# A change to a kernel

A Trainium2 kernel in raw Bass. Each change is traced through the code before it is run; then its result is given, and at the end why.

## The inputs

From the reference program:

~~~python
D_MODEL = 1024
BATCH = 1
SEQ = 512
DEPTH = 2
N_MIXERS = 2
HEAD_DIM = 64
SWA_Q_HEADS = D_MODEL // HEAD_DIM
SWA_KV_HEADS = SWA_Q_HEADS // 4
SWA_GROUP = SWA_Q_HEADS // SWA_KV_HEADS
SWA_WINDOW = 128
FOX_HEADS = D_MODEL // HEAD_DIM
BLOCK = 128
ROPE_THETA = 500000.0
ROT_DIM = HEAD_DIM // 4
N_EXPERTS = 16
N_GROUPS = 4
EXPERTS_PER_GROUP = N_EXPERTS // N_GROUPS
TOP_K = 2
D_EXPERT = D_MODEL // 4
ALPHA = (2.0 * DEPTH) ** 0.25
BETA = (8.0 * DEPTH) ** -0.25
LN_EPS = 1e-5
NEG = -1e30
N_SWA_LAYERS = (DEPTH + 1) // 2
N_FOX_LAYERS = DEPTH // 2
SWA_IN = (SWA_Q_HEADS + 2 * SWA_KV_HEADS) * HEAD_DIM
FOX_IN = 3 * FOX_HEADS * HEAD_DIM + FOX_HEADS
kernel_name = "hybrid_swa_sink_fox_deepnorm_group_moe"
_drawn_inputs = setup_inputs
def setup_inputs(seed: int = 0) -> dict:
    key = jax.random.key(seed)
    ks = jax.random.split(key, 20)
    f32 = jnp.float32
    nrm = lambda k, shape, s: jax.random.normal(k, shape, f32) * s
    qk_cols_swa = (SWA_Q_HEADS + SWA_KV_HEADS) * HEAD_DIM
    v_cols_swa = SWA_KV_HEADS * HEAD_DIM
    swa_w_in = jnp.concatenate([
        nrm(ks[1], (N_SWA_LAYERS, D_MODEL, qk_cols_swa), D_MODEL ** -0.5),
        nrm(ks[2], (N_SWA_LAYERS, D_MODEL, v_cols_swa), D_MODEL ** -0.5 * BETA)], axis=-1)
    fox_hd = FOX_HEADS * HEAD_DIM
    fox_w_in = jnp.concatenate([
        nrm(ks[5], (N_FOX_LAYERS, D_MODEL, 2 * fox_hd), D_MODEL ** -0.5),
        nrm(ks[6], (N_FOX_LAYERS, D_MODEL, fox_hd), D_MODEL ** -0.5 * BETA),
        nrm(ks[7], (N_FOX_LAYERS, D_MODEL, FOX_HEADS), 0.5 * D_MODEL ** -0.5)], axis=-1)
    return {
        "x": jax.random.normal(ks[0], (BATCH, SEQ, D_MODEL), f32),
        "ln_gain": 1.0 + nrm(ks[3], (DEPTH, 2, D_MODEL), 0.02),
        "ln_bias": nrm(ks[4], (DEPTH, 2, D_MODEL), 0.02),
        "swa_w_in": swa_w_in,
        "swa_sinks": nrm(ks[8], (N_SWA_LAYERS, SWA_Q_HEADS), 0.5),
        "swa_w_o": nrm(ks[9], (N_SWA_LAYERS, SWA_Q_HEADS * HEAD_DIM, D_MODEL), (SWA_Q_HEADS * HEAD_DIM) ** -0.5 * BETA),
        "fox_w_in": fox_w_in,
        "fox_b_f": jax.random.uniform(ks[10], (N_FOX_LAYERS, FOX_HEADS), f32, 1.0, 6.0),
        "fox_w_o": nrm(ks[11], (N_FOX_LAYERS, fox_hd, D_MODEL), fox_hd ** -0.5 * BETA),
        "w_router": nrm(ks[12], (D_MODEL, N_EXPERTS), D_MODEL ** -0.5),
        "b_router": nrm(ks[13], (N_EXPERTS,), 0.01),
        "w_gate": nrm(ks[14], (DEPTH, N_EXPERTS, D_MODEL, D_EXPERT), D_MODEL ** -0.5),
        "w_up": nrm(ks[15], (DEPTH, N_EXPERTS, D_MODEL, D_EXPERT), D_MODEL ** -0.5),
        "w_down": nrm(ks[16], (DEPTH, N_EXPERTS, D_EXPERT, D_MODEL), D_EXPERT ** -0.5 * BETA),
    }
def setup_inputs(seed=0):
    import zlib
    import numpy as np
    out = dict(_drawn_inputs(seed))
    spreads = {}
    factors = {'swa_sinks': 7.719}
    for name, (base, spread) in spreads.items():
        noise = np.random.default_rng([zlib.crc32(name.encode()), seed]).standard_normal(out[name].shape)
        drawn = base * np.exp(spread * noise) if base else spread * noise
        out[name] = __import__('jax').numpy.asarray(drawn.astype(out[name].dtype))
    for name, factor in factors.items():
        out[name] = (out[name] * factor).astype(out[name].dtype)
    return out
~~~

## The kernel

This version passes the check below. Parts that the changes do not touch are left out, as marked.

~~~python
import concourse.bass as bass
from concourse import mybir
from contextlib import ExitStack
P = 128
SEQ, D = 512, 1024
HD = 64
NH = D // HD
NKV = NH // 4
WINDOW = 128
NT = SEQ // P
KC = D // P
BLK = 512
NE, NG, TOPK = 16, 4, 2
EPG = NE // NG
F = D // 4
FC = F // P
ROT = HD // 4
DEPTH = 2
ALPHA = (2.0 * DEPTH) ** 0.25
LN_EPS = 1e-5
SCALE = HD ** -0.5
NEG = -1e30
CAP = 96
OVF = (SEQ * TOPK - 1) // CAP
SLOTS = (NE + OVF) * CAP
PAIRS = NH // 2
UNITS = NH * NT
RING = 4
SLOT_WORDS = KC * BLK + FC * D
IN_BLOCKS = (3, 6)
OUT_BLOCKS = 2
IN_USE = (0, IN_BLOCKS[0] + OUT_BLOCKS + NE)
OUT_USE = tuple(IN_USE[l] + IN_BLOCKS[l] for l in range(DEPTH))
IN_ORDER = ((0, 1, 2), (4, 5, 0, 1, 2, 3))
EXP_USE = tuple(OUT_USE[l] + OUT_BLOCKS for l in range(DEPTH))
def trunk(nc, x, ln_gain, ln_bias, swa_w_in, swa_sinks, swa_w_o, fox_w_in, fox_b_f, fox_w_o,
          w_router, b_router, w_gate, w_up, w_down, rope, out):
    fp32, fp32r, bf16, i32, u32 = mybir.dt.float32, mybir.dt.float32r, mybir.dt.bfloat16, mybir.dt.int32, mybir.dt.uint32
    ALU = mybir.AluOpType
    ACT = mybir.ActivationFunctionType
    X = mybir.AxisListType.X
    ctx = ExitStack()
    with ctx:
        def sb(name, shape, dt=fp32):
            return ctx.enter_context(nc.sbuf_tensor(name, shape, dt))
        base = -(-nc.sbuf_base // 32) * 32
        xres = sb("xres", [P, NT, D])
        xT = sb("xT", [P, KC, SEQ])
        ring = sb("ring", [P, RING, SLOT_WORDS])
        lnp = sb("lnp", [P, 2, D])
        ident = sb("ident", [P, P])
        before = sb("before", [P, P])
        ones = sb("ones", [P, P])
        before_b = sb("before_b", [P, P], bf16)
        ones_b = sb("ones_b", [P, P], bf16)
        asn_b = sb("asn_b", [P, NT * NE], bf16)
# ... lines 57 to 62 left out
        wf = sb("wf", [P, KC, NH])
# ... lines 64 to 74 left out
        pos = sb("pos", [P, NT, 2], u32)
        ovf_id = sb("ovf_id", [1, OVF + 1], i32)
        arena_at = -(-nc.sbuf_base // 32) * 32
        arena = sb("arena", [P, 15700])
        def area(at, n, pattern=None, **kw):
            a = arena[:, at:at + n]
            return a.rearrange(pattern, **kw) if pattern else a
        QT = area(0, PAIRS * SEQ, "p (h t) -> p h t", h=PAIRS)
        KT = area(4096, PAIRS * SEQ, "p (h t) -> p h t", h=PAIRS)
        V = area(8192, NT * D, "p (t n) -> p t n", t=NT)
# ... lines 85 to 87 left out
        tok = area(6144, 2 * BLK, "p (b n) -> p b n", b=2)
        V0 = area(7168, NT * F, "p (t n) -> p t n", t=NT)
        zeros = area(14352, D)
        cb = lnp[:, :, :].rearrange("p b (h n) -> p b h n", h=2)
        fz = area(12288, 4 * SEQ, "p (k n) -> p k n", k=4)
        def small(at, *shape):
            n = 1
            for s in shape:
                n *= s
            a = area(at, n)
            if len(shape) == 2:
                return a.rearrange("p (a b) -> p a b", a=shape[0])
            if len(shape) == 3:
                return a.rearrange("p (a b c) -> p a b c", a=shape[0], b=shape[1])
            return a
# ... lines 103 to 120 left out
        hsb = area(6656, 2 * F, "p (b n) -> p b n", b=2)
        hT = area(7168, 2 * FC * CAP, "p (b c n) -> p b c n", b=2, c=FC)
        ysb = area(7680, 2 * D, "p (b n) -> p b n", b=2)
        gy = area(9728, 4 * D, "p (b k n) -> p b k n", b=2, k=2)
        xT_at = base + 4 * NT * D
        ring_at = xT_at + 4 * KC * SEQ
        attn_high = nc.alloc_sbuf_tensor_at("attn_high", [P, KC, SEQ], fp32r, offset=xT_at)
        attn_low = nc.alloc_sbuf_tensor_at("attn_low", [P, KC, SEQ], fp32r, offset=arena_at)
        def behind_block(name, slot, shape):
            return nc.alloc_sbuf_tensor_at(name, shape, fp32r, offset=ring_at + 4 * (slot * SLOT_WORDS + KC * BLK))
        xlow = nc.alloc_sbuf_tensor_at("xlow", [P, KC, SEQ], fp32r, offset=xT_at)
        xhigh = [behind_block(f"xhigh{i}", 2 + i, [P, KC // 2, SEQ]) for i in range(2)]
        x0_high = nc.alloc_sbuf_tensor_at("x0_high", [P, KC, SEQ], fp32r, offset=arena_at + 4 * 8192)
        halves = [behind_block(f"high{i}", i, [P, KC // 2, BLK]) for i in range(RING)]
        lows = [nc.alloc_sbuf_tensor_at(f"low{i}", [P, KC, BLK], fp32r, offset=ring_at + 4 * i * SLOT_WORDS) for i in range(RING)]
        def split(use, pair, c):
            return slot_in(use)[:, c, :], halves[2 * pair + c // 4][:, c % 4, :], lows[use % RING][:, c, :]
        wsplit = [behind_block(f"wsplit{i}", i, [P, 2, KC, P]) for i in range(2)]
        bank = [ctx.enter_context(nc.psum_tensor(f"bank{i}", [P, 512], fp32)) for i in range(8)]
        xs = nc.dram_tensor("xs", [SLOTS, D], fp32).ap()
        ys = nc.dram_tensor("ys", [SLOTS, D], fp32).ap()
        cd = nc.dram_tensor("cd", [NH, SEQ], fp32).ap()
# ... lines 143 to 145 left out
        def S(name):
            if name not in sems:
                sems[name] = ctx.enter_context(nc.semaphore(name))
            return sems[name]
        def chain(eng, name):
            n = [0]
            def link(ins):
                n[0] += 1
                ins.then_inc(S(name), 1)
                eng.wait_ge(S(name), n[0])
            return link
        def slot_in(k):
            return ring[:, k % RING, 0:KC * BLK].rearrange("p (c n) -> p c n", c=KC)
        def slot_down(k):
            return ring[:, k % RING, KC * BLK:SLOT_WORDS].rearrange("p (c n) -> p c n", c=FC)
        def weights_here(eng, k, more=0):
            eng.wait_ge(S(f"w_loaded{k % RING}"), ring_count(k) + more)
        def n_dmas(k):
            return 3 if any(EXP_USE[l] <= k < EXP_USE[l] + NE for l in range(DEPTH)) else 1
        def ring_count(k):
            return 16 * sum(n_dmas(j) for j in range(k % RING, k + 1, RING))
        OV_STEPS = 11
        UNIT = [(hp, n, half) for hp in range(PAIRS) for n in (3, 0, 2, 1) for half in range(2)]
        GROUPS = (IN_BLOCKS[0] * NT, 4 * 4 + 2 * NT)
        def s_bank(u):
            return bank[(0, 1, 2, 7)[u % 4]]
        block = ctx.enter_context(nc.Block())
        @block.sync
        def _(eng):
            def load_x(t):
                eng.dma_start(xres[:, t, :], x[0, t * P:(t + 1) * P, :]).then_inc(S(f"x_in{t}"), 16)
            load_x(0)
            def wait_used(k):
                l = 0 if k < IN_USE[1] else 1
                if k < OUT_USE[l]:
                    j = k - IN_USE[l]
                    eng.wait_ge(S(f"proj_done{l}"), 4 * (j + 1) if l == 0 else max(2 * NT, 4 * (j + 1)))
                elif k < EXP_USE[l]:
                    eng.wait_ge(S(f"wo_done{l}"), OUT_BLOCKS * (NT - 1) + k - OUT_USE[l] + 1)
                else:
                    eng.wait_ge(S(f"y_done{l}"), k - EXP_USE[l] + 1)
            def load_block(k, src):
                if k >= RING:
                    wait_used(k - RING)
                eng.dma_start(slot_in(k), src.rearrange("(c p) n -> p c n", p=P)).then_inc(S(f"w_loaded{k % RING}"), 16)
            def load_expert(s, w, e, sem):
                load_gate_up(s, w, e, sem)
                load_down(s, w, e, sem)
            def load_gate_up(s, w, e, sem):
                gu = slot_in(s)
                eng.dma_start(gu[:, :, 0:F], w_gate[w, e].rearrange("(c p) f -> p c f", p=P)).then_inc(sem, 16)
                eng.dma_start(gu[:, :, F:2 * F], w_up[w, e].rearrange("(c p) f -> p c f", p=P)).then_inc(sem, 16)
            def load_down(s, w, e, sem):
                eng.dma_start(slot_down(s), w_down[w, e].rearrange("(c p) n -> p c n", p=P)).then_inc(sem, 16)
# ... lines 200 to 250 left out
        def _(eng):
            link = chain(eng, "pool_step")
            link(eng.memset(ident[:, :], 0.0))
            eng.affine_select(out=ident[:, :], in_=ident[:, :], compare_op=ALU.not_equal, fill=1.0,
                              base=0, pattern=[[-1, P]], channel_multiplier=1).then_inc(S("ident"), 1)
            eng.wait_ge(S("ident"), 1)
            link(eng.memset(ones[:, :], 1.0))
            link(eng.affine_select(out=before[:, :], in_=ones[:, :], compare_op=ALU.is_ge, fill=0.0,
                                   base=-1, pattern=[[1, P]], channel_multiplier=-1))
            link(eng.memset(band[:, :, :], 0.0))
            link(eng.memset(causal_b[:, :], 0.0))
# ... lines 262 to 268 left out
            link(eng.iota(jo[:, :], [[1, OVF]], base=0, channel_multiplier=0, allow_small_or_imprecise_dtypes=True))
            link(eng.iota(places[:, :], [[1, CAP]], base=0, channel_multiplier=0, allow_small_or_imprecise_dtypes=True))
            link(eng.memset(mhalf[:, :], -0.5))
            link(eng.tensor_copy(before_b[:, :], before[:, :]))
            link(eng.tensor_copy(ones_b[:, :], ones[:, :]))
            link(eng.tensor_copy(ident_b[:, :], ident[:, :]))
            link(eng.tensor_copy(causal_b[:, SEQ - P:SEQ], band[:, 1, :]))
            eng.memset(zeros, 0.0).then_inc(S("consts"), 1)
# ... lines 277 to 284 left out
            def load_norm(l, w):
                eng.dma_start(lnp[:, 0, :], ln_gain[l, w].partition_broadcast(P)).then_inc(S("ln_in"), 16)
                eng.dma_start(lnp[:, 1, :], ln_bias[l, w].partition_broadcast(P)).then_inc(S("ln_in"), 16)
# ... lines 288 to 297 left out
            def load_bias(hp):
                eng.dma_start(cb[:, hp % 2, :, :], cd[2 * hp:2 * hp + 2].partition_broadcast(P)).then_inc(S(f"cb_in{hp % 2}"), 16)
# ... lines 300 to 332 left out
                def gather(t):
                    if t >= 2:
                        eng.wait_ge(S(f"mixed{l}"), t - 1)
                    for k in range(TOPK):
                        eng.indirect_dma_start(gy[:, t % 2, k, :], None, ys,
                                               bass.IndirectOffsetOnAxis(ap=pos[:, t, k:k + 1], axis=0)).then_inc(S(f"gy_in{l}{t % 2}"), 16)
# ... lines 339 to 342 left out
        def _(eng):
            def turn_x(t, a):
                if a == "in":
                    eng.wait_ge(S(f"x_in{t}"), 16)
                else:
                    eng.wait_ge(S(f"x_ready{a}"), t + 1)
                if t >= 1:
                    eng.wait_ge(S(f"xt_act{a}"), t)
                    eng.wait_ge(S(f"xt_dve{a}"), t)
                for c in range(KC):
                    mm = eng.transpose(bank[3 + c // 4][:, (c % 4) * P:(c % 4 + 1) * P],
                                       xres[:, t, c * P:(c + 1) * P], ident[:, :])
                mm.then_inc(S(f"xt_done{a}"), 1)
            eng.wait_ge(S("ident"), 1)
            turn_x(0, "in")
            for l in range(DEPTH):
                def xT_here(a, t):
                    eng.wait_ge(S(f"xt_act{a}"), t + 1)
                    eng.wait_ge(S(f"xt_dve{a}"), t + 1)
                def three(out, ah, al, wh, wl, c):
                    eng.matmul(out, ah, wh, start=(c == 0), stop=False)
                    eng.matmul(out, ah, wl, start=False, stop=False)
                    return eng.matmul(out, al, wh, start=False, stop=(c == KC - 1))
                def project(k, lhs, rhs, use):
                    if k >= 2:
                        eng.wait_ge(S(f"proj_free{l}{k % 2}"), k // 2)
                    weights_here(eng, use)
                    for c in range(KC):
                        mm = eng.matmul(bank[k % 2][:, :], lhs(c), rhs(c), start=(c == 0), stop=(c == KC - 1))
                    mm.then_inc(S(f"proj_done{l}"), 1)
                if l == 0:
                    def turn_heads(k):
                        eng.wait_ge(S("roped"), k + 1)
                        if k >= 2:
                            eng.wait_ge(S("qkT_free"), k - 1)
                        for i in range(4):
                            mm = eng.transpose(bank[5 + k % 2][:, i * P:(i + 1) * P], tok[:, k % 2, i * P:(i + 1) * P], ident[:, :])
                        mm.then_inc(S("qkT_done"), 1)
                    for j in range(IN_BLOCKS[0]):
                        for t in range(NT):
# ... lines 383 to 386 left out
                            for c in range(KC):
# ... lines 388 to 393 left out
                                mm = three(bank[k % 2][:, :], x0_high[:, c, cols], xlow[:, c, cols], wh, wl, c)
                            mm.then_inc(S(f"proj_done{l}"), 1)
                            if k >= 1:
                                turn_heads(k - 1)
                    turn_heads(GROUPS[0] - 1)
                    eng.wait_ge(S("qkT_free"), GROUPS[0])
                else:
                    turn_x(0, "01")
                    for t in range(NT):
                        xT_here("01", t)
                        for b in range(2):
                            if b == 1 and t + 1 < NT:
                                turn_x(t + 1, "01")
                            w = slot_in(IN_USE[1] + b)
                            project(2 * t + b, lambda c: xT[:, c, t * P:(t + 1) * P], lambda c: w[:, c, :], IN_USE[1] + b)
                        if t == 0:
                            eng.wait_ge(S("const_in"), 96)
                        for c in range(KC):
                            mm = eng.matmul(bank[7][0:NH, t * P:(t + 1) * P], wf[:, c, :], xT[:, c, t * P:(t + 1) * P],
                                            start=(c == 0), stop=(c == KC - 1))
                        mm.then_inc(S("forget"), 1)
                    eng.wait_ge(S("x_high"), NT)
                    eng.wait_ge(S("x_low"), NT)
                    for g in range(4 * 4):
                        k = 2 * NT + g
                        eng.wait_ge(S(f"proj_free{l}{k % 2}"), k // 2)
                        eng.wait_ge(S("w_high"), g + 1)
                        eng.wait_ge(S("w_low"), g + 1)
                        for c in range(KC):
                            xh, xl = xhigh[c // 4][:, c % 4, :], xlow[:, c, :]
                            wh, wl = wsplit[g % 2][:, 0, c, :], wsplit[g % 2][:, 1, c, :]
                            mm = three(bank[k % 2][:, :], wh, wl, xh, xl, c)
                        mm.then_inc(S(f"proj_done{l}"), 1)
                    for b in range(2):
                        eng.wait_ge(S(f"proj_free{l}{b}"), GROUPS[1] // 2)
                def keys(n):
                    return (max(n - 1, 0), n + 1) if l == 0 else (0, n + 1)
# ... lines 431 to 474 left out
                def route(t):
                    xT_here(f"{l}0", t)
                    if t == 0:
                        eng.wait_ge(S("const_in"), 96)
                    for c in range(KC):
                        mm = eng.matmul(bank[7][:, t * NE:(t + 1) * NE], xT[:, c, t * P:(t + 1) * P], wr[:, c, :],
                                        start=(c == 0), stop=(c == KC - 1))
                    mm.then_inc(S(f"logits{l}"), 1)
# ... lines 483 to 504 left out
                def turn_rows(b):
                    for c in range(KC):
                        mm = eng.transpose(bank[c // 4][:, (c % 4) * P:(c % 4) * P + CAP], xe[0:CAP, b, c * P:(c + 1) * P], ident[0:CAP, 0:CAP])
                    return mm
                def gate_up(b, use):
                    w = slot_in(use)
                    for c in range(KC):
                        mm = eng.matmul(bank[2 + b][0:CAP, :], xeT[:, b, c, :], w[:, c, :], start=(c == 0), stop=(c == KC - 1))
                    return mm
                def turn_h(b):
                    for c in range(FC):
                        mm = eng.transpose(bank[4][:, c * P:c * P + CAP], hsb[0:CAP, b, c * P:(c + 1) * P], ident[0:CAP, 0:CAP])
                    return mm
                def down(b, use):
                    w = slot_down(use)
                    for half in range(2):
                        for c in range(FC):
                            mm = eng.matmul(bank[5 + half][0:CAP, :], hT[:, b, c, :], w[:, c, half * BLK:(half + 1) * BLK],
                                            start=(c == 0), stop=(c == FC - 1))
                    return mm
# ... lines 525 to 539 left out
                def down_of(e, b, use, reused):
                    eng.wait_ge(S(f"hT_ready{l}"), e + 1)
                    if reused:
                        eng.wait_ge(S(f"y_act{l}"), e)
                        eng.wait_ge(S(f"y_dve{l}"), e)
                    down(b, use).then_inc(S(f"y_done{l}"), 1)
# ... lines 546 to 577 left out
        def _(eng):
            def evac_x(a, t):
                eng.wait_ge(S(f"xt_done{a}"), t + 1)
                eng.copy(xT[:, 0:4, t * P:(t + 1) * P], bank[3][:, :].rearrange("p (c n) -> p c n", c=4)).then_inc(S(f"xt_act{a}"), 1)
            def high_weights(g):
                use = IN_USE[1] + 2 + g // 4
                weights_here(eng, use)
                if g >= 2:
                    eng.wait_ge(S("proj_done1"), 2 * NT + g - 1)
                eng.copy(wsplit[g % 2][:, 0, :, :], slot_in(use)[:, :, (g % 4) * P:(g % 4 + 1) * P]).then_inc(S("w_high"), 1)
            def in_weights_high(p):
                j = p // KC
                w, high, _ = split(j, j % 2, p % KC)
                weights_here(eng, j)
                if j >= 2:
                    eng.wait_ge(S("proj_done0"), NT * (j - 1))
                eng.copy(high, w).then_inc(S("in_high"), 1)
            def x_high(t):
                eng.wait_ge(S("xt_donein"), t + 1)
                for half in range(2):
                    ins = eng.copy(x0_high[:, 4 * half:4 * half + 4, t * P:(t + 1) * P],
                                   bank[3 + half][:, :].rearrange("p (c n) -> p c n", c=4))
                ins.then_inc(S("xt_actin"), 1)
# ... lines 601 to 603 left out
            for l in range(DEPTH):
# ... lines 605 to 623 left out
                else:
                    eng.wait_ge(S("fz_abs"), 1)
                    eng.activation(fz[0:NH, 1, :], fz[0:NH, 1, :], ACT.Exp, scale=-1.0).then_inc(S("act_step"), 1)
                    eng.wait_ge(S("act_step"), 1)
                    eng.activation(fz[0:NH, 1, :], fz[0:NH, 1, :], ACT.Ln, bias=1.0).then_inc(S("fz_ln"), 1)
                    for g in range(4 * 4):
                        k = 2 * NT + g
                        if g % 2 == 0:
                            eng.wait_ge(S("proj_done1"), k + 1)
                            j, i = k // 4 - 2, k % 4
                            dst = QT[:, 4 * j + i, :] if j < 2 else KT[:, 4 * (j - 2) + i, :]
                            eng.copy(dst, bank[0][:, :]).then_inc(S("proj_free10"), 1)
                        if g + 2 < 4 * 4:
                            high_weights(g + 2)
                def expo(u):
                    hp, n, half = UNIT[u]
                    nk = P * (min(n, 1) + 1) + 1 if l == 0 else P * (n + 1)
                    eng.wait_ge(S(f"sp_ready{l}"), u + 1)
                    eng.activation(sp[:, u % 4, 0:nk], sp[:, u % 4, 0:nk], ACT.Exp, bias=nmax[:, u % 8:u % 8 + 1], scale=-1.0,
                                   accum_out=rsum[:, u % 8:u % 8 + 1]).then_inc(S(f"exp_done{l}"), 1)
                def out_weights_high(p):
                    w, high, _ = split(OUT_USE[l] + p // KC, p // KC, p % KC)
                    weights_here(eng, OUT_USE[l] + p // KC)
                    eng.copy(high, w).then_inc(S(f"out_high{l}"), 1)
                def out_high_part(k):
                    hp, n, _ = UNIT[2 * k]
                    eng.wait_ge(S(f"pv_done{l}"), 2 * k + 2)
                    eng.copy(attn_high[:, hp, n * P:(n + 1) * P], bank[5 + k % 2][:, 0:P]).then_inc(S(f"aT_high{l}"), 1)
# ... lines 652 to 674 left out
                def load_rows(e, b):
                    eng.dma_start(xe[0:CAP, b, :], xs_t[e]).then_inc(S(f"xe_in{l}{b}"), 16)
                def store_rows(e, b):
                    eng.wait_ge(S(f"y_dve{l}"), e + 1)
                    eng.wait_ge(S(f"y_act{l}"), e + 1)
                    eng.dma_start(ys_t[e], ysb[0:CAP, b, :]).then_inc(S(f"y_stored{l}{b}"), 16)
                def evac_rows(e, b):
                    eng.wait_ge(S(f"xeT_done{l}"), e + 1)
                    eng.copy(xeT[:, b, 0:4, :], bank[0][:, :].rearrange("p (c n) -> p c n", c=4)[:, :, 0:CAP]).then_inc(S(f"xeT_act{l}"), 1)
                def silu(e, b):
                    eng.wait_ge(S(f"gu_done{l}"), e + 1)
                    eng.activation(ssb[0:CAP, b, :], bank[2 + b][0:CAP, 0:F], ACT.Silu).then_inc(S(f"silu{l}"), 1)
                def evac_y(e, b, stored):
                    eng.wait_ge(S(f"y_done{l}"), e + 1)
                    if stored is not None:
                        eng.wait_ge(S(f"y_stored{l}{b}"), stored)
                    eng.copy(ysb[0:CAP, b, 0:BLK], bank[5][0:CAP, :]).then_inc(S(f"y_act{l}"), 1)
# ... lines 692 to 722 left out
                with eng.If(n_ovf > 0):
                    eng.wait_ge(S(f"y_stored{l}0"), 16 * NE // 2)
                    with eng.Fori(0, OVF) as j:
                        eng.wait_ge(S(f"ov_turn{l}"), OV_STEPS * (j + 1) + 1)
                        eng.copy(xeT[:, 0, 0:4, :], bank[0][:, :].rearrange("p (c n) -> p c n", c=4)[:, :, 0:CAP]).then_inc(S(f"ov_turn{l}"), 1)
                        eng.wait_ge(S(f"ov_turn{l}"), OV_STEPS * (j + 1) + 4)
                        eng.activation(ssb[0:CAP, 0, :], bank[2][0:CAP, 0:F], ACT.Silu).then_inc(S(f"ov_turn{l}"), 1)
                        eng.wait_ge(S(f"ov_turn{l}"), OV_STEPS * (j + 1) + 9)
                        eng.copy(ysb[0:CAP, 0, 0:BLK], bank[5][0:CAP, :]).then_inc(S(f"ov_turn{l}"), 1)
                def state_high(t):
                    evac_x(f"{l}1", t)
                    eng.wait_ge(S(f"xt_act{l}1"), t + 1)
                    eng.wait_ge(S(f"xt_dve{l}1"), t + 1)
                    for half in range(2):
                        ins = eng.copy(xhigh[half][:, :, t * P:(t + 1) * P], xT[:, 4 * half:4 * half + 4, t * P:(t + 1) * P])
                    ins.then_inc(S("x_high"), 1)
                if l + 1 < DEPTH:
                    state_high(0)
                    for t in range(NT):
                        if t == NT - 1:
                            high_weights(0)
                            high_weights(1)
                        for b in range(2):
                            eng.wait_ge(S("proj_done1"), 2 * t + b + 1)
                            eng.copy(V[:, t, b * BLK:(b + 1) * BLK], bank[b][:, :]).then_inc(S(f"proj_free1{b}"), 1)
                            if b == 0 and t + 1 < NT:
                                state_high(t + 1)
        @block.vector
        def _(eng):
            link = chain(eng, "dve_step")
            def evac_x_tile(a, t):
                eng.wait_ge(S(f"xt_done{a}"), t + 1)
                eng.tensor_copy(xT[:, 4:8, t * P:(t + 1) * P], bank[4][:, :].rearrange("p (c n) -> p c n", c=4)).then_inc(S(f"xt_dve{a}"), 1)
            def low_weights(g):
                use = IN_USE[1] + 2 + g // 4
                eng.wait_ge(S("w_high"), g + 1)
                if g >= 2:
                    eng.wait_ge(S("proj_done1"), 2 * NT + g - 1)
                weights_here(eng, use)
                eng.tensor_tensor(wsplit[g % 2][:, 1, :, :], slot_in(use)[:, :, (g % 4) * P:(g % 4 + 1) * P],
                                  wsplit[g % 2][:, 0, :, :], ALU.subtract).then_inc(S("w_low"), 1)
            norms = [0]
            def norm(l, w, t):
                v = xres[:, t, :]
                if t == 0:
                    norms[0] += 1
                    eng.wait_ge(S("ln_in"), 32 * norms[0])
                eng.bn_stats(stats[:, t, 0, :], xres[:, t, 0:BLK])
                link(eng.bn_stats(stats[:, t, 1, :], xres[:, t, BLK:D]))
                eng.bn_aggr(mv[:, t, :], stats[:, t, :, :].rearrange("p a b -> p (a b)")).then_inc(S(f"ln_stats{l}{w}"), 1)
                eng.wait_ge(S(f"ln_stats{l}{w}"), t + 1)
                link(eng.scalar_tensor_tensor(v, v, mv[:, t, 0:1], lnp[:, 0, :], ALU.subtract, ALU.mult))
                eng.wait_ge(S(f"rstd{l}{w}"), t + 1)
                eng.scalar_tensor_tensor(v, v, rstd[:, t:t + 1], lnp[:, 1, :], ALU.mult, ALU.add).then_inc(S(f"x_ready{l}{w}"), 1)
            def in_weights_low(p):
                w, high, low = split(p // KC, p // KC % 2, p % KC)
                eng.wait_ge(S("in_high"), p + 1)
                eng.tensor_tensor(low, w, high, ALU.subtract).then_inc(S("in_low"), 1)
            def x_low(t):
                eng.wait_ge(S("xt_actin"), t + 1)
                for half in range(2):
                    cols = slice(t * P, (t + 1) * P)
                    ins = eng.tensor_tensor(xlow[:, 4 * half:4 * half + 4, cols], bank[3 + half][:, :].rearrange("p (c n) -> p c n", c=4),
                                            x0_high[:, 4 * half:4 * half + 4, cols], ALU.subtract)
                ins.then_inc(S("xt_dvein"), 1)
# ... lines 788 to 792 left out
            for l in range(DEPTH):
                if l == 0:
                    def evac_heads(k):
                        eng.wait_ge(S("qkT_done"), k + 1)
                        j, t = k // NT, k % NT
                        dst = QT[:, 4 * j:4 * j + 4, :] if j < 2 else KT[:, 0:4, :]
                        eng.tensor_copy(dst[:, :, t * P:(t + 1) * P],
                                        bank[5 + k % 2][:, :].rearrange("p (h n) -> p h n", h=4)).then_inc(S("qkT_free"), 1)
# ... lines 801 to 828 left out
                            in_weights_low(KC * (j + 1) + 2 * t + 1)
                    evac_heads(GROUPS[0] - 1)
                else:
                    for t in range(NT):
                        if t == NT - 1:
                            low_weights(0)
                            low_weights(1)
                        eng.wait_ge(S("x_high"), t + 1)
                        eng.wait_ge(S("forget"), t + 1)
                        for half in range(2):
                            part = xT[:, 4 * half:4 * half + 4, t * P:(t + 1) * P]
                            ins = eng.tensor_tensor(xlow[:, 4 * half:4 * half + 4, t * P:(t + 1) * P], part,
                                                    xhigh[half][:, :, t * P:(t + 1) * P], ALU.subtract)
                        ins.then_inc(S("x_low"), 1)
                    z, az, ls, c = (fz[0:NH, k, :] for k in range(4))
                    link(eng.tensor_scalar(z, bank[7][0:NH, :], bf[:, 0:1], None, ALU.add))
                    link(eng.tensor_scalar(az, z, -1.0, None, ALU.mult))
# ... lines 846 to 851 left out
                    eng.tensor_scalar(c, c, -1.0 / SCALE, None, ALU.mult).then_inc(S("decay"), 1)
                    for g in range(4 * 4):
                        k = 2 * NT + g
                        if g % 2 == 1:
                            eng.wait_ge(S("proj_done1"), k + 1)
                            j, i = k // 4 - 2, k % 4
                            dst = QT[:, 4 * j + i, :] if j < 2 else KT[:, 4 * (j - 2) + i, :]
                            eng.tensor_copy(dst, bank[1][:, :]).then_inc(S("proj_free11"), 1)
                        if g + 2 < 4 * 4:
                            low_weights(g + 2)
                    eng.wait_ge(S("cd_out"), 16)
                def mask_and_max(u):
                    hp, n, half = UNIT[u]
                    h = 2 * hp + half
                    eng.wait_ge(S(f"s_done{l}"), u + 1)
                    if u >= 4:
                        eng.wait_ge(S(f"pT_done{l}"), u - 3)
                    s, o, m = s_bank(u), sp[:, u % 4, :], nmax[:, u % 8:u % 8 + 1]
                    if l == 0:
                        nk = P * (min(n, 1) + 1)
                        bias = band[:, :, :].rearrange("p a k -> p (a k)")[:, 2 * P - nk:2 * P]
                        eng.tensor_copy(o[:, nk:nk + 1], sink[:, h:h + 1])
                        eng.tensor_tensor_reduce(out=o[:, 0:nk], in0=s[:, 0:nk], in1=bias, scale=-SCALE,
                                                 scalar=sink[:, h:h + 1], op0=ALU.add, op1=ALU.min,
                                                 accum_out=m).then_inc(S("sp_ready0"), 1)
                    else:
                        if u % (2 * NT) == 0:
                            eng.wait_ge(S(f"cb_in{hp % 2}"), 16 * (hp // 2 + 1))
                        nk = P * (n + 1)
                        eng.tensor_tensor_reduce(out=o[:, 0:nk], in0=s[:, 0:nk], in1=cb[:, hp % 2, half, 0:nk],
                                                 scale=-SCALE, scalar=-NEG, op0=ALU.add, op1=ALU.min,
                                                 accum_out=m).then_inc(S("sp_ready1"), 1)
                def normalise(u):
                    hp, n, half = UNIT[u]
                    nk = P * (min(n, 1) + 1) if l == 0 else P * (n + 1)
                    eng.wait_ge(S(f"exp_done{l}"), u + 1)
                    link(eng.reciprocal(rinv[:, u % 8:u % 8 + 1], rsum[:, u % 8:u % 8 + 1]))
                    eng.tensor_scalar(sp[:, u % 4, 0:nk], sp[:, u % 4, 0:nk], rinv[:, u % 8:u % 8 + 1], None, ALU.mult).then_inc(S(f"p_ready{l}"), 1)
                def evac_out(k):
                    hp, n, _ = UNIT[2 * k]
                    eng.wait_ge(S(f"aT_high{l}"), k + 1)
                    eng.tensor_tensor(attn_low[:, hp, n * P:(n + 1) * P], bank[5 + k % 2][:, 0:P],
                                      attn_high[:, hp, n * P:(n + 1) * P], ALU.subtract).then_inc(S(f"aT_ready{l}"), 1)
# ... lines 895 to 927 left out
                def over(a, n):
                    return a.unsqueeze(2).to_broadcast([P, a.shape[1], n])
                def tiles(a):
                    return a.unsqueeze(1).to_broadcast([P, NT, a.shape[1]])
# ... lines 932 to 1004 left out
                def evac_rows(e, b):
                    eng.wait_ge(S(f"xeT_done{l}"), e + 1)
                    eng.tensor_copy(xeT[:, b, 4:8, :], bank[1][:, :].rearrange("p (c n) -> p c n", c=4)[:, :, 0:CAP]).then_inc(S(f"xeT_dve{l}"), 1)
                def evac_hT(e, b):
                    eng.wait_ge(S(f"hT_done{l}"), e + 1)
                    eng.tensor_copy(hT[:, b, :, :], bank[4][:, 0:F].rearrange("p (c n) -> p c n", c=FC)[:, :, 0:CAP]).then_inc(S(f"hT_ready{l}"), 1)
                def times_up(e, b):
                    eng.wait_ge(S(f"silu{l}"), e + 1)
                    eng.tensor_tensor(hsb[0:CAP, b, :], ssb[0:CAP, b, :], bank[2 + b][0:CAP, F:2 * F], ALU.mult).then_inc(S(f"h_ready{l}"), 1)
                def evac_y(e, b, stored):
                    eng.wait_ge(S(f"y_done{l}"), e + 1)
                    if stored is not None:
                        eng.wait_ge(S(f"y_stored{l}{b}"), stored)
                    eng.tensor_copy(ysb[0:CAP, b, BLK:D], bank[6][0:CAP, :]).then_inc(S(f"y_dve{l}"), 1)
# ... lines 1019 to 1048 left out
                        eng.tensor_copy(hT[:, 0, :, :], bank[4][:, 0:F].rearrange("p (c n) -> p c n", c=FC)[:, :, 0:CAP]).then_inc(S(f"ov_turn{l}"), 1)
                        eng.wait_ge(S(f"ov_turn{l}"), OV_STEPS * (j + 1) + 9)
                        eng.tensor_copy(ysb[0:CAP, 0, BLK:D], bank[6][0:CAP, :]).then_inc(S(f"ov_turn{l}"), 1)
                for t in range(NT):
                    eng.wait_ge(S(f"gy_in{l}{t % 2}"), 32 * (t // 2 + 1))
                    if t == 0:
                        eng.wait_ge(S(f"scaled{l}"), NT)
                    v = xres[:, t, :]
                    link(eng.scalar_tensor_tensor(v, gy[:, t % 2, 0, :], gates[:, t, 0:1], v, ALU.mult, ALU.add))
                    if l + 1 < DEPTH and t >= 1:
                        evac_x_tile(f"{l}1", t - 1)
                    eng.scalar_tensor_tensor(v, gy[:, t % 2, 1, :], gates[:, t, 1:2], v, ALU.mult, ALU.add).then_inc(S(f"mixed{l}"), 1)
                    eng.wait_ge(S(f"mixed{l}"), t + 1)
                    norm(l, 1, t)
                if l + 1 < DEPTH:
                    evac_x_tile(f"{l}1", NT - 1)
_INS = ["x", "ln_gain", "ln_bias", "swa_w_in", "swa_sinks", "swa_w_o", "fox_w_in", "fox_b_f", "fox_w_o",
        "w_router", "b_router", "w_gate", "w_up", "w_down"]
def kernel(**inputs):
    import numpy as np
    import concourse.bacc as bacc
    from concourse.bass_utils import run_bass_kernel_spmd
    half = ROT // 2
    inv_freq = np.power(np.float32(500000.0), -np.arange(half, dtype=np.float32) * np.float32(2.0 / ROT)).astype(np.float32)
    ang = np.arange(SEQ, dtype=np.float32)[:, None] * inv_freq[None, :]
    rope = np.stack([np.tile(np.cos(ang), 2), np.tile(np.sin(ang), 2)], axis=1).astype(np.float32)
    nc = bacc.Bacc("TRN2", target_bir_lowering=False, num_devices=1)
    arrays, args = {}, []
    for name in _INS:
        a = np.ascontiguousarray(inputs[name])
        arrays[f"in_{name}"] = a
        args.append(nc.dram_tensor(f"in_{name}", a.shape, mybir.dt.from_np(a.dtype), kind="ExternalInput").ap())
    arrays["rope"] = rope
    args.append(nc.dram_tensor("rope", rope.shape, mybir.dt.float32, kind="ExternalInput").ap())
    args.append(nc.dram_tensor("out", (1, SEQ, D), mybir.dt.float32, kind="ExternalOutput").ap())
    trunk(nc, *args)
    r = run_bass_kernel_spmd(nc, [arrays], core_ids=[0])
    return r.results[0]["out"]
~~~

## The check

Each version is built for the chip and then run in the instruction-level simulator with its race detector on. The run must end, and the outputs must be finite and agree with the reference within bounds. A version can fail by a data race, a semaphore race, a deadlock, NaN or inf, wrong values, a read of memory that it has not written, or a refusal by the build. The simulator fills memory that was never written with NaN and refuses most reads of bytes that still belong to an earlier tile.

## Change 1, to the kernel above

~~~diff
--- before.py
+++ after.py
@@ -49,8 +49,6 @@
         ring = sb("ring", [P, RING, SLOT_WORDS])
         lnp = sb("lnp", [P, 2, D])
         ident = sb("ident", [P, P])
-        before = sb("before", [P, P])
-        ones = sb("ones", [P, P])
         before_b = sb("before_b", [P, P], bf16)
         ones_b = sb("ones_b", [P, P], bf16)
         asn_b = sb("asn_b", [P, NT * NE], bf16)
@@ -75,7 +73,7 @@
         pos = sb("pos", [P, NT, 2], u32)
         ovf_id = sb("ovf_id", [1, OVF + 1], i32)
         arena_at = -(-nc.sbuf_base // 32) * 32
-        arena = sb("arena", [P, 15700])
+        arena = sb("arena", [P, 12288 + KC * SEQ + 2 * KC * NH])
         def area(at, n, pattern=None, **kw):
             a = arena[:, at:at + n]
             return a.rearrange(pattern, **kw) if pattern else a
@@ -88,8 +86,9 @@
         tok = area(6144, 2 * BLK, "p (b n) -> p b n", b=2)
         V0 = area(7168, NT * F, "p (t n) -> p t n", t=NT)
         zeros = area(14352, D)
+        ones, before = area(14352, P), area(14352 + P, P)
         cb = lnp[:, :, :].rearrange("p b (h n) -> p b h n", h=2)
-        fz = area(12288, 4 * SEQ, "p (k n) -> p k n", k=4)
+        fz = area(4096, 4 * SEQ, "p (k n) -> p k n", k=4)
         def small(at, *shape):
             n = 1
             for s in shape:
@@ -121,7 +120,7 @@
         hsb = area(6656, 2 * F, "p (b n) -> p b n", b=2)
         hT = area(7168, 2 * FC * CAP, "p (b c n) -> p b c n", b=2, c=FC)
         ysb = area(7680, 2 * D, "p (b n) -> p b n", b=2)
-        gy = area(9728, 4 * D, "p (b k n) -> p b k n", b=2, k=2)
+        gy = area(0, 4 * D, "p (b k n) -> p b k n", b=2, k=2)
         xT_at = base + 4 * NT * D
         ring_at = xT_at + 4 * KC * SEQ
         attn_high = nc.alloc_sbuf_tensor_at("attn_high", [P, KC, SEQ], fp32r, offset=xT_at)
@@ -129,7 +128,8 @@
         def behind_block(name, slot, shape):
             return nc.alloc_sbuf_tensor_at(name, shape, fp32r, offset=ring_at + 4 * (slot * SLOT_WORDS + KC * BLK))
         xlow = nc.alloc_sbuf_tensor_at("xlow", [P, KC, SEQ], fp32r, offset=xT_at)
-        xhigh = [behind_block(f"xhigh{i}", 2 + i, [P, KC // 2, SEQ]) for i in range(2)]
+        x1_high = nc.alloc_sbuf_tensor_at("x1_high", [P, KC, SEQ], fp32r, offset=arena_at + 4 * 12288)
+        wf_parts = nc.alloc_sbuf_tensor_at("wf_parts", [P, 2, KC, NH], fp32r, offset=arena_at + 4 * (12288 + KC * SEQ))
         x0_high = nc.alloc_sbuf_tensor_at("x0_high", [P, KC, SEQ], fp32r, offset=arena_at + 4 * 8192)
         halves = [behind_block(f"high{i}", i, [P, KC // 2, BLK]) for i in range(RING)]
         lows = [nc.alloc_sbuf_tensor_at(f"low{i}", [P, KC, BLK], fp32r, offset=ring_at + 4 * i * SLOT_WORDS) for i in range(RING)]
@@ -165,7 +165,7 @@
         def ring_count(k):
             return 16 * sum(n_dmas(j) for j in range(k % RING, k + 1, RING))
         OV_STEPS = 11
-        UNIT = [(hp, n, half) for hp in range(PAIRS) for n in (3, 0, 2, 1) for half in range(2)]
+        UNIT = [(hp, n, half) for hp in range(PAIRS) for n in (0, 3, 1, 2) for half in range(2)]
         GROUPS = (IN_BLOCKS[0] * NT, 4 * 4 + 2 * NT)
         def s_bank(u):
             return bank[(0, 1, 2, 7)[u % 4]]
@@ -254,8 +254,8 @@
             eng.affine_select(out=ident[:, :], in_=ident[:, :], compare_op=ALU.not_equal, fill=1.0,
                               base=0, pattern=[[-1, P]], channel_multiplier=1).then_inc(S("ident"), 1)
             eng.wait_ge(S("ident"), 1)
-            link(eng.memset(ones[:, :], 1.0))
-            link(eng.affine_select(out=before[:, :], in_=ones[:, :], compare_op=ALU.is_ge, fill=0.0,
+            link(eng.memset(ones, 1.0))
+            link(eng.affine_select(out=before, in_=ones, compare_op=ALU.is_ge, fill=0.0,
                                    base=-1, pattern=[[1, P]], channel_multiplier=-1))
             link(eng.memset(band[:, :, :], 0.0))
             link(eng.memset(causal_b[:, :], 0.0))
@@ -269,8 +269,8 @@
             link(eng.iota(jo[:, :], [[1, OVF]], base=0, channel_multiplier=0, allow_small_or_imprecise_dtypes=True))
             link(eng.iota(places[:, :], [[1, CAP]], base=0, channel_multiplier=0, allow_small_or_imprecise_dtypes=True))
             link(eng.memset(mhalf[:, :], -0.5))
-            link(eng.tensor_copy(before_b[:, :], before[:, :]))
-            link(eng.tensor_copy(ones_b[:, :], ones[:, :]))
+            link(eng.tensor_copy(before_b[:, :], before))
+            link(eng.tensor_copy(ones_b[:, :], ones))
             link(eng.tensor_copy(ident_b[:, :], ident[:, :]))
             link(eng.tensor_copy(causal_b[:, SEQ - P:SEQ], band[:, 1, :]))
             eng.memset(zeros, 0.0).then_inc(S("consts"), 1)
@@ -363,13 +363,6 @@
                     eng.matmul(out, ah, wh, start=(c == 0), stop=False)
                     eng.matmul(out, ah, wl, start=False, stop=False)
                     return eng.matmul(out, al, wh, start=False, stop=(c == KC - 1))
-                def project(k, lhs, rhs, use):
-                    if k >= 2:
-                        eng.wait_ge(S(f"proj_free{l}{k % 2}"), k // 2)
-                    weights_here(eng, use)
-                    for c in range(KC):
-                        mm = eng.matmul(bank[k % 2][:, :], lhs(c), rhs(c), start=(c == 0), stop=(c == KC - 1))
-                    mm.then_inc(S(f"proj_done{l}"), 1)
                 if l == 0:
                     def turn_heads(k):
                         eng.wait_ge(S("roped"), k + 1)
@@ -401,26 +394,30 @@
                     turn_x(0, "01")
                     for t in range(NT):
                         xT_here("01", t)
+                        cols = slice(t * P, (t + 1) * P)
                         for b in range(2):
+                            k = 2 * t + b
                             if b == 1 and t + 1 < NT:
                                 turn_x(t + 1, "01")
-                            w = slot_in(IN_USE[1] + b)
-                            project(2 * t + b, lambda c: xT[:, c, t * P:(t + 1) * P], lambda c: w[:, c, :], IN_USE[1] + b)
-                        if t == 0:
-                            eng.wait_ge(S("const_in"), 96)
-                        for c in range(KC):
-                            mm = eng.matmul(bank[7][0:NH, t * P:(t + 1) * P], wf[:, c, :], xT[:, c, t * P:(t + 1) * P],
-                                            start=(c == 0), stop=(c == KC - 1))
-                        mm.then_inc(S("forget"), 1)
-                    eng.wait_ge(S("x_high"), NT)
-                    eng.wait_ge(S("x_low"), NT)
+                            if t == 0:
+                                eng.wait_ge(S("v_low"), KC * (b + 1))
+                            else:
+                                eng.wait_ge(S(f"proj_free{l}{b}"), t)
+                            for c in range(KC):
+                                _, wh, wl = split(IN_USE[1] + b, b, c)
+                                mm = three(bank[b][:, :], x1_high[:, c, cols], xlow[:, c, cols], wh, wl, c)
+                            mm.then_inc(S(f"proj_done{l}"), 1)
+                    eng.wait_ge(S("wf_low"), 1)
+                    for c in range(KC):
+                        mm = three(bank[7][0:NH, :], wf_parts[:, 0, c, :], wf_parts[:, 1, c, :], x1_high[:, c, :], xlow[:, c, :], c)
+                    mm.then_inc(S("forget"), 1)
                     for g in range(4 * 4):
                         k = 2 * NT + g
                         eng.wait_ge(S(f"proj_free{l}{k % 2}"), k // 2)
                         eng.wait_ge(S("w_high"), g + 1)
                         eng.wait_ge(S("w_low"), g + 1)
                         for c in range(KC):
-                            xh, xl = xhigh[c // 4][:, c % 4, :], xlow[:, c, :]
+                            xh, xl = x1_high[:, c, :], xlow[:, c, :]
                             wh, wl = wsplit[g % 2][:, 0, c, :], wsplit[g % 2][:, 1, c, :]
                             mm = three(bank[k % 2][:, :], wh, wl, xh, xl, c)
                         mm.then_inc(S(f"proj_done{l}"), 1)
@@ -582,8 +579,7 @@
             def high_weights(g):
                 use = IN_USE[1] + 2 + g // 4
                 weights_here(eng, use)
-                if g >= 2:
-                    eng.wait_ge(S("proj_done1"), 2 * NT + g - 1)
+                eng.wait_ge(S("proj_done1"), 2 * NT + g - 1 if g >= 2 else 2 * NT - 1)
                 eng.copy(wsplit[g % 2][:, 0, :, :], slot_in(use)[:, :, (g % 4) * P:(g % 4 + 1) * P]).then_inc(S("w_high"), 1)
             def in_weights_high(p):
                 j = p // KC
@@ -628,6 +624,8 @@
                     eng.activation(fz[0:NH, 1, :], fz[0:NH, 1, :], ACT.Ln, bias=1.0).then_inc(S("fz_ln"), 1)
                     for g in range(4 * 4):
                         k = 2 * NT + g
+                        if g == 2 * 4:
+                            eng.wait_ge(S("cd_out"), 16)
                         if g % 2 == 0:
                             eng.wait_ge(S("proj_done1"), k + 1)
                             j, i = k // 4 - 2, k % 4
@@ -730,23 +728,27 @@
                         eng.wait_ge(S(f"ov_turn{l}"), OV_STEPS * (j + 1) + 9)
                         eng.copy(ysb[0:CAP, 0, 0:BLK], bank[5][0:CAP, :]).then_inc(S(f"ov_turn{l}"), 1)
                 def state_high(t):
-                    evac_x(f"{l}1", t)
-                    eng.wait_ge(S(f"xt_act{l}1"), t + 1)
-                    eng.wait_ge(S(f"xt_dve{l}1"), t + 1)
+                    eng.wait_ge(S(f"xt_done{l}1"), t + 1)
                     for half in range(2):
-                        ins = eng.copy(xhigh[half][:, :, t * P:(t + 1) * P], xT[:, 4 * half:4 * half + 4, t * P:(t + 1) * P])
-                    ins.then_inc(S("x_high"), 1)
+                        ins = eng.copy(x1_high[:, 4 * half:4 * half + 4, t * P:(t + 1) * P],
+                                       bank[3 + half][:, :].rearrange("p (c n) -> p c n", c=4))
+                    ins.then_inc(S(f"xt_act{l}1"), 1)
                 if l + 1 < DEPTH:
+                    for p in range(2 * KC):
+                        w, high, _ = split(IN_USE[1] + p // KC, p // KC, p % KC)
+                        weights_here(eng, IN_USE[1] + p // KC)
+                        eng.copy(high, w).then_inc(S("v_high"), 1)
+                    eng.copy(wf_parts[:, 0, :, :], wf[:, :, :]).then_inc(S("v_high"), 1)
                     state_high(0)
                     for t in range(NT):
-                        if t == NT - 1:
-                            high_weights(0)
-                            high_weights(1)
                         for b in range(2):
                             eng.wait_ge(S("proj_done1"), 2 * t + b + 1)
                             eng.copy(V[:, t, b * BLK:(b + 1) * BLK], bank[b][:, :]).then_inc(S(f"proj_free1{b}"), 1)
                             if b == 0 and t + 1 < NT:
                                 state_high(t + 1)
+                            if b == 0 and t == NT - 1:
+                                high_weights(0)
+                                high_weights(1)
         @block.vector
         def _(eng):
             link = chain(eng, "dve_step")
@@ -829,17 +831,8 @@
                             in_weights_low(KC * (j + 1) + 2 * t + 1)
                     evac_heads(GROUPS[0] - 1)
                 else:
-                    for t in range(NT):
-                        if t == NT - 1:
-                            low_weights(0)
-                            low_weights(1)
-                        eng.wait_ge(S("x_high"), t + 1)
-                        eng.wait_ge(S("forget"), t + 1)
-                        for half in range(2):
-                            part = xT[:, 4 * half:4 * half + 4, t * P:(t + 1) * P]
-                            ins = eng.tensor_tensor(xlow[:, 4 * half:4 * half + 4, t * P:(t + 1) * P], part,
-                                                    xhigh[half][:, :, t * P:(t + 1) * P], ALU.subtract)
-                        ins.then_inc(S("x_low"), 1)
+                    low_weights(0)
+                    low_weights(1)
                     z, az, ls, c = (fz[0:NH, k, :] for k in range(4))
                     link(eng.tensor_scalar(z, bank[7][0:NH, :], bf[:, 0:1], None, ALU.add))
                     link(eng.tensor_scalar(az, z, -1.0, None, ALU.mult))
@@ -852,6 +845,8 @@
                     eng.tensor_scalar(c, c, -1.0 / SCALE, None, ALU.mult).then_inc(S("decay"), 1)
                     for g in range(4 * 4):
                         k = 2 * NT + g
+                        if g == 2 * 4 + 1:
+                            eng.wait_ge(S("cd_out"), 16)
                         if g % 2 == 1:
                             eng.wait_ge(S("proj_done1"), k + 1)
                             j, i = k // 4 - 2, k % 4
@@ -859,7 +854,6 @@
                             eng.tensor_copy(dst, bank[1][:, :]).then_inc(S("proj_free11"), 1)
                         if g + 2 < 4 * 4:
                             low_weights(g + 2)
-                    eng.wait_ge(S("cd_out"), 16)
                 def mask_and_max(u):
                     hp, n, half = UNIT[u]
                     h = 2 * hp + half
@@ -1049,6 +1043,20 @@
                         eng.tensor_copy(hT[:, 0, :, :], bank[4][:, 0:F].rearrange("p (c n) -> p c n", c=FC)[:, :, 0:CAP]).then_inc(S(f"ov_turn{l}"), 1)
                         eng.wait_ge(S(f"ov_turn{l}"), OV_STEPS * (j + 1) + 9)
                         eng.tensor_copy(ysb[0:CAP, 0, BLK:D], bank[6][0:CAP, :]).then_inc(S(f"ov_turn{l}"), 1)
+                if l + 1 < DEPTH:
+                    for p in range(2 * KC):
+                        w, high, low = split(IN_USE[1] + p // KC, p // KC, p % KC)
+                        eng.wait_ge(S("v_high"), p + 1)
+                        eng.tensor_tensor(low, w, high, ALU.subtract).then_inc(S("v_low"), 1)
+                    eng.wait_ge(S("v_high"), 2 * KC + 1)
+                    eng.tensor_tensor(wf_parts[:, 1, :, :], wf[:, :, :], wf_parts[:, 0, :, :], ALU.subtract).then_inc(S("wf_low"), 1)
+                def state_low(t):
+                    eng.wait_ge(S(f"xt_act{l}1"), t + 1)
+                    for half in range(2):
+                        cols = slice(t * P, (t + 1) * P)
+                        ins = eng.tensor_tensor(xlow[:, 4 * half:4 * half + 4, cols], bank[3 + half][:, :].rearrange("p (c n) -> p c n", c=4),
+                                                x1_high[:, 4 * half:4 * half + 4, cols], ALU.subtract)
+                    ins.then_inc(S(f"xt_dve{l}1"), 1)
                 for t in range(NT):
                     eng.wait_ge(S(f"gy_in{l}{t % 2}"), 32 * (t // 2 + 1))
                     if t == 0:
@@ -1056,12 +1064,12 @@
                     v = xres[:, t, :]
                     link(eng.scalar_tensor_tensor(v, gy[:, t % 2, 0, :], gates[:, t, 0:1], v, ALU.mult, ALU.add))
                     if l + 1 < DEPTH and t >= 1:
-                        evac_x_tile(f"{l}1", t - 1)
+                        state_low(t - 1)
                     eng.scalar_tensor_tensor(v, gy[:, t % 2, 1, :], gates[:, t, 1:2], v, ALU.mult, ALU.add).then_inc(S(f"mixed{l}"), 1)
                     eng.wait_ge(S(f"mixed{l}"), t + 1)
                     norm(l, 1, t)
                 if l + 1 < DEPTH:
-                    evac_x_tile(f"{l}1", NT - 1)
+                    state_low(NT - 1)
 _INS = ["x", "ln_gain", "ln_bias", "swa_w_in", "swa_sinks", "swa_w_o", "fox_w_in", "fox_b_f", "fox_w_o",
         "w_router", "b_router", "w_gate", "w_up", "w_down"]
 def kernel(**inputs):
~~~

### Trace

1. The hunks, in order.
- `before` and `ones` lose their own tensors. The arena goes from 15700 to 12288+4096+256 = 16640 words.
- `ones, before` become arena 14352..14608, inside `zeros`. `fz` moves from 12288 to 4096.
- `gy` moves from 9728 to 0.
- `xhigh` (tails of ring slots 2 and 3) is replaced by `x1_high` (arena 12288..16384). `wf_parts` is new (16384..16640).
- `UNIT` changes the tile order to (0, 3, 1, 2).
- The Pool constants are re-spelled.
- PE: `project` is removed. The layer 1 V projection becomes three-term with `v_low`, `proj_free1b` and banks 0/1. The forget projection becomes one group in bank 7 after `wf_low`, incrementing `forget` once. The `x_high`/`x_low` waits go.
- ACT: `high_weights` gains a `proj_done1` wait for g < 2. There is a `cd_out` wait at g = 8. `state_high` copies from banks 3/4. `v_high` copies are added.
- DVE: the four-trip loop at the head of layer 1 goes, and two `low_weights` calls remain. `cd_out` moves to g = 9. The `v_low`, `wf_low` and `state_low` code is added.

2. Space. The arena grows 940 words and the two tensors give back 256, a net 684 words or 2736 bytes per partition. The large tensors are xres 4096, xT 4096, ring 4·6144 = 24576, lnp 2048 and arena 16640, together 51456 words = 205824 bytes against about 212992. That leaves 7168 bytes for the small tensors. Several declarations are left out, so the full total cannot be formed.

3. Constants. Is `ones` overwritten before its last use? The copies to `before_b` and `ones_b` go through `link`, which waits for each completion, and only afterwards comes `eng.memset(zeros, 0.0)`. The new AP names are passed without indexing, which suits an AP. `x0_high` ends at 12288, below 14352. Nothing printed reads fp32 `ones` or `before` later.

4. V weights. IN_USE[1] = 3+2+16 = 21, so uses 21 and 22 sit in slots 1 and 2. For p = 0, ACT copies slot 1's chunk 0 to `halves[0]`, the tail of slot 0. For p = 15 it copies slot 2's chunk 7 to `halves[3]`, the tail of slot 3. Those tails held `w_down` of the last layer 0 experts; ACT reaches this code after its `evac_y` calls, which wait `y_done0`, or after the overflow steps. DVE then writes `low` in place over the block, one chunk at a time, after `v_high >= p+1`, so ACT's read of that chunk is finished. PE waits `v_low >= 8` for b = 0 and 16 for b = 1. The in-place blocks are released at `proj_done1 >= 8`, which is when the V groups are all done: `max(2 * NT, 4 * (j + 1))` gives 8 for both.

5. Does `wsplit` overwrite `halves` too early? `wsplit[0]` and `wsplit[1]` sit in the tails of slots 0 and 1, that is `halves[0]` and `halves[1]`, used by b = 0 only. `high_weights(0)` now waits `proj_done1 >= 2*NT - 1 = 7`. The groups run k = 0..7, and the seventh increment is k = 6, the last b = 0 group. PE matmuls complete in program order according to the Trainium skill's TensorE page, so that wait covers every read of those halves.

6. State tiles. `turn_x(0)` fills banks 3/4 and increments `xt_done01`. ACT copies to `x1_high` and increments `xt_act01`. DVE waits that and subtracts into `xlow`, incrementing `xt_dve01`. PE's `xT_here("01", t)` waits both at t+1, and `turn_x(t + 1)` waits both at t+1 before refilling. For t = 3, `state_low(3)` follows the mixing loop on DVE. `rstd01` has its producer outside the printed lines (norm_rstd is left out), and the old code depended on it at the same point. There is no cycle here: `v_high` and `v_low` depend only on weights.

7. Moved areas. `x1_high` starts at 12288, above V's end, and `gy` at 0..4096 no longer meets V (8192..12288) or `x1_high`. Do QT writes hit `gy`? The first QT copy waits `proj_done1 >= 9`, and PE reaches that group only after `xt_dve01 = 4`, which follows the last `gy` reads on DVE. The names between `fz` and `hsb` are left out, so other tenants of 0..4096 stay unseen.

8. `fz` at 4096..6144 overlaps KT rows 0 to 3. KT writes begin at j = 2, g = 8. ACT waits `cd_out` at g = 8, and DVE at g = 9, its first odd group there. DVE's earlier `fz` operations precede `decay`, on which the `cd` store presumably depends. Closed as far as printed.

9. The removed DVE loop. Its waits were `eng.wait_ge(S("x_high"), t + 1)` and `eng.wait_ge(S("forget"), t + 1)`; on the last trip `forget >= 4` held before the next read, `link(eng.tensor_scalar(z, bank[7][0:NH, :], bf[:, 0:1], None, ALU.add))`. What takes that wait's place? The new sequence is `low_weights(0)`, `low_weights(1)`, then the same read of bank 7. `low_weights(0)` waits `w_high >= 1` and the weights of use 23; its `proj_done1` wait exists only for g >= 2. `low_weights(1)` waits `w_high >= 2` and use 23 again.

10. What do those waits imply? `w_high = 2` means ACT has passed `proj_done1 >= 7`. PE's program after the seventh increment is: the eight-chunk, 24-matmul group k = 7, its increment to 8, then `wait_ge(S("wf_low"), 1)`, then 24 matmuls into `bank[7][0:NH, :]`, then `mm.then_inc(S("forget"), 1)`. Thus 7 is reached one whole V group before the forget matmuls begin. Nothing DVE has waited for lies after them.

11. Could a later link close it? `link` waits only on `dve_step`, DVE's own counter. `wf_low` is incremented by DVE before, so it orders the matmuls after the subtraction, not the read after the matmuls. No printed wait on `forget` remains in the new DVE branch: the hunk runs from `else:` to the `tensor_scalar` without a gap. The read of bank 7 and the PE writes of bank 7 have no ordering in either direction.

12. Timing does not decide it. If DVE arrives first it takes stale bank contents from layer 0's logits; if it arrives during the matmuls, the Trainium skill's PSUM page calls TensorE writing and VectorE reading one bank × quadrant a collision; both touch partitions 0..15. If it arrives after, the values are right but the pair is still unordered.

13. Remaining hunks. The new `UNIT` order keeps pairs (2k, 2k+1) at one tile, which `out_high_part` and `evac_out` need; scores and turn_probs are partly left out. Dropping `const_in` before the forget matmuls is covered, since `route(0)` on PE waited 96 in layer 0, and ACT's `wf` copy comes after results that depend on it. PE's first V groups reuse banks 0/1, whose `xeT` readers on ACT and DVE precede `v_high` and `v_low` on the same queues.

14. Weighing. One fault stands: the bank 7 read lost its only wait on `forget`. It is present on every schedule, so a race detector should report it before stale decay values could reach a comparison. Wrong values are the second possibility, and a space refusal cannot be wholly excluded. The forecast is a data race on bank 7.

Verdict before the run: it fails with a data race (chance of passing: 4 in 100).

### Result

The version read memory that it had not written, or went out of bounds.

~~~text
RuntimeError: Attempt to read data for psum tensor bank7 (id: 8) accessed memory that's partially uninitialized
~~~

## Trying a fix

Steps 9 to 12 found this: the message's psum tensor bank7 (its id 8 is a handle) is read by the first `tensor_scalar` before PE's forget group fills it. A repair can wait for the single `forget` increment directly before that read.

~~~diff
--- before.py
+++ after.py
@@ -834,4 +834,5 @@
                     low_weights(0)
                     low_weights(1)
+                    eng.wait_ge(S("forget"), 1)
                     z, az, ls, c = (fz[0:NH, k, :] for k in range(4))
                     link(eng.tensor_scalar(z, bank[7][0:NH, :], bf[:, 0:1], None, ALU.add))
~~~

`forget` rises once, after all 24 matmuls over the 512 columns, so a wait for 1 orders the whole read. No cycle appears: PE's group needs `v_low`, `wf_low` and the state tiles, all issued earlier on DVE, and its V groups need only ACT's earlier copies. No space is added. The remaining risk is a second fault in left-out lines, such as a tenant under the moved `fz` or `gy`, or a later use of `zeros`. Passing is likely. Chance of passing: 87 in 100.

The patched version passed the check.

The pass confirms that the one wait on `forget` cures the fault, and no left-out line raised another. It adds no order beyond what the read needs and gives up no part of the change. The try's "directly before that read" is one place of several: the wait could also stand ahead of `low_weights(0)`, since the forget group needs no `w_low`, but it would then order both weight splits behind the forget group. The try's "its V groups need only ACT's earlier copies" is too narrow: the V groups also wait for `v_low` and `xt_dve01` from DVE, and the high state tiles come from ACT. All of these are issued ahead of the new wait or do not depend on it, so there is still no cycle. The patched version was not run on a chip.

## Why change 1 failed

The rule is the message's: a read of PSUM that nothing has written is refused. `bank[7][0:NH, :]` covers 512 columns. The printed earlier uses of the bank are narrower: `route` fills NT * NE = 64 columns, and layer 0's units in `s_bank` use at most 2 * 128 = 256. In the passing kernel the removed loop waited `forget` up to 4. A chip could be harmed too (not run): an early read takes stale data, and one during the matmuls is a collision, and either would spoil the decay.

The trace in hindsight. Steps 9 to 11 found the missing wait and the bank. Steps 12 and 14 failed on the kind of failure. Step 12 says DVE takes "stale bank contents from layer 0's logits", which assumes that those logits fill what is read. They cover 64 columns of 512, and layer 0's `nk = P * (min(n, 1) + 1)` reaches 256. That count would have raised unwritten columns before the run.

Step 14 then says "a race detector should report it before stale decay values could reach a comparison", without asking whether the read itself would be refused. The order was also countable: the two weight splits start at `2 * NT - 1`, one 24-matmul group before the forget group, so nothing kept the read from coming early, and the message shows that it did. The unordered pair is real, but the checker met the unwritten bytes first. The trace named no second fault, and the patched version showed none.

To carry over. When a rewrite removes a loop, list each wait in it that guarded a later reader outside the loop. For an unguarded PSUM read, count which of its columns any earlier instruction wrote, since a read of unwritten columns can be refused before a race is reported.
